# A change to a kernel

A Trainium2 kernel in raw Bass. Each change is traced through the code before it is run; then its result is given, and at the end why.

## The inputs

From the reference program:

~~~python
D_MODEL = 1024
BATCH = 1
SEQ = 256
DEPTH = 1
GRID_W = 64
N_MEM = 256
EPS = 1e-6
ATT_HEADS = 8
ATT_KV_HEADS = 2
ATT_HEAD_DIM = 64
ATT_WIDTH = ATT_HEADS * ATT_HEAD_DIM
KV_WIDTH = ATT_KV_HEADS * ATT_HEAD_DIM
ROPE_THETA = 10000.0
Q_BLOCK = 128
SGU_GROUPS = 4
SGU_WIDTH = 512
SGU_GROUP_CH = SGU_WIDTH // SGU_GROUPS
SGU_CHUNK = 128
IN_COLS = ATT_WIDTH + 2 * KV_WIDTH + 2 * SGU_WIDTH + 2 * D_MODEL
X_HEADS = 4
X_HEAD_DIM = 128
X_WIDTH = X_HEADS * X_HEAD_DIM
N_GROUPS = 4
EXPERTS_PER_GROUP = 4
N_EXPERTS = N_GROUPS * EXPERTS_PER_GROUP
TOP_K = 2
D_EXPERT = 512
DEPTH_2 = 2
N_MIXERS = 2
SB_HEADS = 16
SB_HEAD_DIM = D_MODEL // SB_HEADS
RET_HEADS = 8
RET_QK_DIM = D_MODEL // RET_HEADS
RET_V_DIM = 2 * RET_QK_DIM
RET_CHUNK = 128
ROPE_BASE = 10000.0
N_EXPERTS_2 = 16
EXPERTS_PER_GROUP_2 = N_EXPERTS_2 // N_GROUPS
D_EXPERT_2 = D_MODEL // 2
N_SB = (DEPTH_2 + 1) // 2
N_RET = DEPTH_2 // 2
DEEPNORM_ALPHA = (2 * DEPTH_2) ** 0.25
LN_EPS = 1e-5
def setup_inputs(seed=0):
    out = dict(first_inputs(seed))
    for name, value in second_inputs(seed + 1).items():
        if name != "x":
            out[name + "_2"] = value
    return out
def setup_inputs(seed=0):
    import zlib
    import numpy as np
    out = dict(_drawn_inputs(seed))
    spreads = {}
    factors = {'b_rg': 2.683, 'ret_gn_g_2': 8.0, 'router_b_2': 8.0}
    for name, (base, spread) in spreads.items():
        noise = np.random.default_rng([zlib.crc32(name.encode()), seed]).standard_normal(out[name].shape)
        drawn = base * np.exp(spread * noise) if base else spread * noise
        out[name] = __import__('jax').numpy.asarray(drawn.astype(out[name].dtype))
    for name, factor in factors.items():
        out[name] = (out[name] * factor).astype(out[name].dtype)
    return out
~~~

## The kernel

This version passes the check below. Parts that the changes do not touch are left out, as marked.

~~~python
from contextlib import ExitStack
import concourse.bass as bass
import numpy as np
from concourse import mybir
F32 = mybir.dt.float32
F32R = mybir.dt.float32r
I32 = mybir.dt.int32
U32 = mybir.dt.uint32
ALU = mybir.AluOpType
ACT = mybir.ActivationFunctionType
AX = mybir.AxisListType.X
P = 128
SEQ = 256
NT = SEQ // P
D = 1024
KC = D // P
# ... lines 17 to 23 stand in the diff
PER = 3
EPS_RMS = 1e-6
# ... lines 26 to 30 left out
C_ID, C_NEGU, C_NEG1, C_CAUSAL, C_NEGMASK, C_PREFIX, C_ONES, C_SLOT = [i * P for i in range(8)]
# ... lines 32 to 69 left out
def build(nc, A, out, stop, final_ready):
    ctx = ExitStack()
    def sb(name, shape, dt=F32):
        return ctx.enter_context(nc.sbuf_tensor(name, shape, dt))
    sems = {}
    def S(name):
        if name not in sems:
            sems[name] = ctx.enter_context(nc.semaphore(name))
        return sems[name]
# ... lines 79 to 81 left out
    WHI = sb("WHI", [P, QUARTERS, PAN // QUARTERS], F32R)
    WLO = sb("WLO", [P, QUARTERS, PAN // QUARTERS], F32R)
# ... lines 84 to 89 left out
    def slot(r):
        return ring_lo[:, r, :] if r < DRING else ring_hi[:, r - DRING, :]
# ... lines 92 to 110 left out
    AROW = sb("AROW", [P, 2, 512])
    MASK = sb("MASK", [P, 2, P], F32R)
    UNREAD = sb("UNREAD", [P, 1])
    SILC = sb("SILC", [P, KC, 32])
# ... lines 115 to 135 left out
    def cst(at, n=P, rows=slice(0, P)):
        return CST[rows, at:at + n]
# ... lines 138 to 145 left out
    def claim(pe, key, pool):
        b = POOLS[pool][turn[pool] % 4]
        turn[pool] += 1
        if uses[b]:
            pe.wait_ge(drained[b], uses[b])
        uses[b] += 1
        assert key not in where, key
        where[key] = (b, uses[b])
        return ps[:, b, :]
    def fill(ins, key):
        ins.then_inc(filled[where[key][0]], 1)
    def result(eng, key):
        b, k = where[key]
        eng.wait_ge(filled[b], k)
        return ps[:, b, :]
# ... lines 161 to 169 left out
    ada = [A["ada_w_2"][s // 2, s % 2] for s in range(4)]
    w_in, w_ckv, sbw, rtw = A["w_in"][0], A["w_ckv"][0], A["sb_w_in_2"][0], A["ret_w_in_2"][0]
    stream = [(("ckv", j), k8(w_ckv, 512 * j)) for j in range(2)]
    IN = [("q", 0, 512), ("kv", 512, 256), ("su", 768, 512), ("sv", 1280, 512), ("ga0", 1792, 512),
# ... lines 174 to 181 stand in the diff
    stream += [(("cq", 0), k8(A["w_cq"][0], 0)), (("co", 0), k4(A["w_co"][0], 0))]
    stream += [(("moe", 0), None)]
    stream += [(("sb", j), k8(sbw, 512 * j)) for j in range(6)]
    stream += [(("sb_out", j), k4(A["sb_w_out_2"][0], 512 * j)) for j in range(2)]
    stream += [(("moe", 1), None)]
    stream += [(("ret", j), k8(rtw, 512 * j)) for j in range(12)]
    stream += [(("ret_out", j), k4(A["ret_w_out_2"][0], 512 * j)) for j in range(4)]
# ... lines 189 to 191 left out
    stream = [x for key, src in stream for x in [(key, src)] + ada_panels(ADA_AFTER.get(key, ()))]
    if stop:
        last = max(i for i, (key, _) in enumerate(stream) if key[0] == stop[0] and (len(stop) == 1 or key[1] == stop[1]))
        stream = stream[:last + 1]
    DIRECT = ("ada",)
    place, count, user, turn_d = {}, [0] * RING, [None] * RING, 0
    split_no = {}
    last_split = None
    for key, src in stream:
        for j in range(1 if src else PER * NE):
# ... lines 202 to 210 left out
            place[key, j] = (r, count[r], before)
            user[r] = (key, j)
        if src and key[0] not in DIRECT:
            split_no[key] = len(split_no)
            last_split = key
# ... lines 216 to 222 stand in the diff
        assert taken[progress[0]] == key, (taken[progress[0]], key)
        progress[0] += 1
        r, landed_at, _ = place[key, 0]
        pe.wait_ge(landed[r], landed_at)
        w = stream[order.index(key)][1][1]
        return slot(r)[:, 0:w].rearrange("p (c n) -> p c n", n=n)
# ... lines 229 to 241 left out
    SU, SV = zv(1536, NT, 512), zv(2560, NT, 512)
# ... lines 243 to 284 left out
    def _(pe):
        def mm(o, l, r, start, stop):
            return nc.tensor.matmul(o, l, r, start=start, stop=stop, skip_group_check=True)
# ... lines 288 to 299 left out
        def quarters(key, n):
            assert taken[progress[0]] == key, (taken[progress[0]], key)
            progress[0] += 1
            size = stream[order.index(key)][1][1] // QUARTERS
            for q in range(QUARTERS):
                pe.wait_ge(S("lo_split"), QUARTERS * split_no[key] + q + 1)
# ... lines 306 to 313 left out
        def project(key, n=512):
# ... lines 315 to 340 left out
        def out_project(key, panels, at=0):
# ... lines 342 to 366 left out
        def ada_flush():
            if pending:
                n = pending.pop()
                read(pe, ("ada", n))
                o = claim(pe, ("adac", n), "A")
                for f in range(4):
                    ins = mm(o[:, f:f + 1], AROW[:, 0, f * P:(f + 1) * P], cst(C_PICK, 1), True, True)
                fill(ins, ("adac", n))
        def ada_panel(n):
            ada_flush()
            w = panel(pe, ("ada", n), 512)
            if n == 0:
                pe.wait_ge(S("silu_c"), 1)
            o = claim(pe, ("ada", n), "A")
            for c in range(KC):
                g = 32 * (c % 4)
                ins = mm(o[g:g + 32, :], SILC[:, c, :], w[:, c, :], c < 4, c >= 4)
# ... lines 384 to 395 stand in the diff
                pe.wait_ge(drained[b], uses[b])
            for _ in range(n):
# ... lines 398 to 400 left out
        for i in range(2):
            o = claim(pe, ("vec", i), "B")
# ... lines 403 to 420 left out
        for nme, _, w in IN:
# ... lines 422 to 508 left out
        def moe(L):
# ... lines 510 to 522 left out
            acc = [claim(pe, ("y", L, i), "A") for i in range(4)]
# ... lines 524 to 529 left out
            mm(acc[3], YH[0][:, 0:P], YH[0], True, False).then_inc(m(L, "x_gu"), 1)
# ... lines 531 to 540 left out
            def gather(a, done):
# ... lines 542 to 549 left out
                ins.then_inc(done, 1)
            def gate_up(a, wg, wu, done):
# ... lines 552 to 554 left out
                ins.then_inc(done, 1)
            def turn_h(a, done):
# ... lines 557 to 559 left out
                ins.then_inc(done, 1)
            def down(a, wd, done):
# ... lines 562 to 564 left out
                ins.then_inc(done, 1)
# ... lines 566 to 574 left out
            def expert(e, i, a, first, final):
# ... lines 576 to 582 left out
                for j in range(2):
                    pe.wait_ge(landed[s[j]], 16 * i + at[j])
# ... lines 585 to 597 left out
                pe.wait_ge(landed[s[2]], 16 * i + at[2])
# ... lines 599 to 634 left out
        if ("sb", 0) in order:
            pe.wait_ge(S("x_ready"), 1)
            transposes("sbx", lambda t, c: X[:, t, c * P:(c + 1) * P], KC)
            keep_warm(4)
# ... lines 639 to 649 stand in the diff
            gate_rows(0)
            def logits(key, h, pool, stop):
                o = claim(pe, key, pool)
                r = half_rows(h)
                mm(o[:, 0:256], SKT[r, h // 2, 0:P], SQT[r, h // 2, :], True, stop)
# ... lines 655 to 662 stand in the diff
            def accumulate(h):
                pe.wait_ge(S("sp"), h + 1)
                o = ps[:, where[("z2", h)][0], :]
                e = SE[:, h, :]
                mm(o[:, 0:256], cst(C_NEGU), e[:, 0:256], False, False)
                mm(o[:, 256:384], cst(C_NEGU), e[:, 256:384], False, False)
                mm(o[:, 128:256], cst(C_NEG1), e[:, 256:384], False, False)
# ... lines 670 to 693 left out
        if ("ret", 0) in order:
            pe.wait_ge(S("x_ready"), 3)
            transposes("rx", lambda t, c: X[:, t, c * P:(c + 1) * P], KC)
            keep_warm(4)
# ... lines 698 to 713 stand in the diff
            for j in range(4, 8):
                for t in range(NT):
                    read(pe, (("ret", j), t))
            def ret_scores(h):
                o = claim(pe, ("rs", h), "B")
                mm(o[:, 0:256], RKT[:, h, 0:P], RQT[:, h, :], True, False)
                fill(mm(o[:, 256:384], RKT[:, h, P:SEQ], RQT[:, h, P:SEQ], False, True), ("rs", h))
            def ret_values(h):
                read(pe, ("rs", h))
                o = claim(pe, ("rv", h), "A")
# ... lines 724 to 726 left out
                fill(mm(o[:, 256:512], s[:, 256:384], RV[:, 1, 256 * h:256 * h + 256], False, True), ("rv", h))
            ret_scores(0)
# ... lines 729 to 735 stand in the diff
            transposes("ro", lambda t, c: RG[:, t, c * P:(c + 1) * P], 16)
            turned("ro", 16)
            out_project("ret_out", 4)
# ... lines 739 to 744 left out
    def _(sp):
        blocks_done = [None]
        def wait_expert_read(L, e, j):
            if j == 0:
                sp.wait_ge(m(L, "table"), 1)
                blocks_done[0] = sp.value_load(TBL[0:1, L, 2, bass.ds(e, 1)], min_val=1, max_val=48)
            done = blocks_done[0]
            wait_expert(sp, L, "gu" if j < 2 else "y", e + 1)
            sp.wait_ge(m(L, "x_gu" if j < 2 else "xdone"), done)
        def wait_slot(key, j):
            before = place[key, j][2]
            if before is None:
                return
# ... lines 758 to 765 stand in the diff
                sp.wait_ge(*freed_by[old])
        def load(r, src, size):
            sp.dma_start(slot(r)[:, 0:size].rearrange("p (c n) -> p c n", n=src.shape[2]), src).then_inc(landed[r], 16)
# ... lines 769 to 771 left out
        sp.dma_start(MEM, A["mem"][0].rearrange("(t p) d -> p t d", p=P)).then_inc(S("mem_in"), 16)
        sp.dma_start(CST[:, :], A["cst"]).then_inc(S("cst_in"), 16)
        sp.wait_ge(S("vec_in"), 16 * 8)
        for key, src in stream:
            if key == ("ckv", 1):
                sp.dma_start(X[:, :, :], A["x"][0].rearrange("(t p) d -> p t d", p=P)).then_inc(S("x_in"), 16)
# ... lines 778 to 791 left out
        sp.wait_ge(S("x_ready"), final_ready)
        sp.dma_start(out.rearrange("o (t p) d -> p (o t) d", p=P), X[:, :, :]).then_inc(S("stored"), 16)
        sp.wait_ge(S("stored"), 16)
# ... lines 795 to 807 left out
    def _(act):
# ... lines 809 to 836 left out
        splits = [0]
        def split_next(key):
            n = splits[0]
            assert split_keys[n] == key, (key, split_keys[n])
            splits[0] += 1
            r, landed_at, _ = place[key, 0]
            act.wait_ge(landed[r], landed_at)
            size = stream[order.index(key)][1][1] // QUARTERS
            for q in range(QUARTERS):
                if n and q < QUARTERS - 1:
                    act.wait_ge(S("quarter_read"), (QUARTERS - 1) * (n - 1) + q + 1)
                elif n:
                    act.wait_ge(*freed_by[split_keys[n - 1]])
                nc.scalar.activation(WHI[:, q, 0:size], slot(r)[:, q * size:(q + 1) * size], Copy).then_inc(S("hi_split"), 1)
        def turn_split(key, chunks, at=0):
# ... lines 852 to 863 left out
        def move(key, dst, src=slice(0, 512), func=Copy, **k):
# ... lines 865 to 875 left out
        nc.scalar.activation(MASK[:, 1, :], cst(C_NEGMASK), Copy).then_inc(S("mask_ready"), 1)
        nc.scalar.activation(SILC[:, :, :], bc(VT[:, 0, V_C:V_C + 8], [8, 32], 2), ACT.Silu).then_inc(S("silu_c"), 1)
# ... lines 878 to 892 left out
        for t in range(NT):
            o = result(act, (("in", "kv"), t))
            nc.scalar.activation(GV[:, t, :], o[:, 128:256], Copy)
            drain(nc.scalar.activation(QK5[:, t, 512:640], o[:, 0:128], Copy), (("in", "kv"), t))
        for nme, v, after in (("su", SU, "sv"), ("sv", SV, "ga0")):
            split_next(("in", after))
            for t in range(NT):
                move((("in", nme), t), v[:, t, :], func=ACT.Gelu_apprx_tanh)
        for nme, v, h, after in (("ga0", GA, 0, "ga1"), ("ga1", GA, 1, "gb0"), ("gb0", GBT, 0, "gb1"), ("gb1", GBT, 1, None)):
            if after:
# ... lines 903 to 908 stand in the diff
            move(("ada", n), AROW[:, 0, :])
        def attention(tag, heads, scale, fillers):
            def exps(h):
                act.wait_ge(S(f"{tag}_max"), h + 1)
                if h >= 2:
                    result(act, (tag, "p", h - 2))
                o = result(act, (tag, "s", h))
# ... lines 916 to 920 left out
            for h in range(heads):
                if h + 1 < heads:
                    exps(h + 1)
                if h < len(fillers):
                    ada_copy(fillers[h])
                if h >= 2:
# ... lines 927 to 933 stand in the diff
        turn_split("mg", KC)
# ... lines 935 to 944 stand in the diff
        def moe(L):
# ... lines 946 to 960 left out
            def swt_out(a, done):
                nc.scalar.activation(SELT_[a], ps[:, B_TR, 0:SEQ], Copy)
                nc.scalar.activation(WSLOT[a], ps[:, B_TR, SEQ:SEQ + 1], Copy).then_inc(done, 1)
            def silu(a, done):
                nc.scalar.activation(SG[a][CAP:P, :], ps[0:CAP, B_GU, :], ACT.Silu).then_inc(done, 1)
            def ht_out(a, done):
                nc.scalar.activation(HT[a].rearrange("p c s -> p (c s)"), ps[:, B_GU, 0:SEQ], Copy).then_inc(done, 1)
            def yh_out(a, done):
                nc.scalar.activation(YH[a], ps[:, B_Y, :], Copy, scale=WSLOT[a]).then_inc(done, 1)
# ... lines 970 to 1010 left out
        if ("sb", 0) in order:
            act.wait_ge(S("ada_set"), 1)
            result(act, ("y", 0, 3))
            split_next(("sb", 0))
            turn_split("sbx", KC)
            for j in range(4):
                split_next(("sb", j + 1))
                for f in range(2):
                    q = 4 * (j % 2) + 2 * f
                    move((("sb", j), f), halves((SQT if j < 2 else SKT)[:, q:q + 2, :]), scale=(ATT_SCALE if j < 2 else 1.0))
# ... lines 1021 to 1035 stand in the diff
                nc.scalar.activation(g, g, ACT.Ln, bias=1.0).then_inc(S("log1p"), 1)
# ... lines 1037 to 1043 stand in the diff
        if ("ret", 0) in order:
            act.wait_ge(S("ada_set"), 3)
            result(act, ("y", 1, 3))
            split_next(("ret", 0))
            turn_split("rx", KC)
            for j in range(4):
# ... lines 1050 to 1058 stand in the diff
            turn_out("rk", KC, lambda c: RKT[:, c, :])
            for j in range(6, 8):
                split_next(("ret", j + 1))
# ... lines 1062 to 1073 stand in the diff
        if NLAYER > 2:
            moe(2)
    norms = []
    @block.vector
    def _(dve):
        V = nc.vector
        chain = [0]
        def link(ins):
            chain[0] += 1
            ins.then_inc(S("dve"), 1)
            dve.wait_ge(S("dve"), chain[0])
        def power(n, par):
            norms.append((n, par))
        def rstd(k):
            dve.wait_ge(S("rstd"), k)
        def moments(x, width, eps, rms, par=0):
            k = max(1, width // 512)
            for t in range(NT):
                for i in range(k):
                    w = width // k
                    ins = V.bn_stats(ST[:, par, t, i, :], x(t)[:, i * w:(i + 1) * w])
            link(ins)
            for t in range(NT):
                ins = V.bn_aggr(MV[:, par, t, :], ST[:, par, t, 0:k, :])
            link(ins)
            mean, var = MV[:, par, :, 0], MV[:, par, :, 1]
            if rms:
                link(V.tensor_tensor(MS[:, par, 0:NT], mean, mean, ALU.mult))
                ins = V.scalar_tensor_tensor(out=MS[:, par, 0:NT], in0=MS[:, par, 0:NT], scalar=eps, in1=var, op0=ALU.add, op1=ALU.add)
            else:
                ins = V.tensor_scalar(MS[:, par, 0:NT], var, eps, None, ALU.add)
            ins.then_inc(S("square"), 1)
            power(NT, par)
            return len(norms)
        def rms_to(dst, x, done):
# ... lines 1109 to 1111 left out
            ins.then_inc(done, 1)
# ... lines 1113 to 1126 left out
        def turn_split(key, chunks, at=0):
            scale, shift = TURN.get(key, (None, None))
            for j in range((chunks + 1) // 2):
# ... lines 1130 to 1132 left out
                if shift:
# ... lines 1134 to 1137 left out
                    drain(V.tensor_tensor(HTL[:, both, :], hT[:, both, :], HTH[:, both, :].bitcast(F32), ALU.subtract), (key, j))
                    continue
                for c in (2 * j, 2 * j + 1):
                    i = o[:, (c % 2) * SEQ:(c % 2) * SEQ + SEQ]
                    hi, lo = high(at + c).bitcast(F32), low(at + c)
                    if scale:
                        ins = V.scalar_tensor_tensor(out=lo, in0=i, scalar=scale(c), in1=hi, op0=ALU.mult, op1=ALU.subtract)
# ... lines 1145 to 1150 stand in the diff
            drain(V.tensor_tensor(HTL[rows, c, :], o[rows, 0:SEQ], HTH[rows, c, :].bitcast(F32), ALU.subtract), key)
        dve.wait_ge(S("mem_in"), 16)
        rms_to(MEMN, MEM, S("xn_ready"))
        for i, r in enumerate((60, 96)):
            o = result(dve, ("vec", i))
# ... lines 1156 to 1163 stand in the diff
        dve.wait_ge(S("pos_in"), 16)
        dve.wait_ge(S("cst_in"), 16)
        link(V.tensor_copy(POSF[:, :], POS[:, :]))
        link(V.tensor_tensor(ANG.rearrange("p (t i) -> p t i", t=NT), bc(POSF[:, :], [NT, 64], 2), bc(cst(C_INVF, 64), [NT, 64], 1), ALU.mult))
        V.tensor_scalar(KK[:, 0, :], ANG, 1.0 / (2 * np.pi), 0.25, ALU.mult, ALU.add)
        link(V.tensor_scalar(KK[:, 1, :], ANG, 1.0 / (2 * np.pi), None, ALU.mult))
        magic = 1.5 * 2.0 ** 23
        link(V.tensor_scalar(KK, KK, magic, None, ALU.add))
        link(V.tensor_scalar(KK, KK, magic, None, ALU.subtract))
        link(V.scalar_tensor_tensor(out=RR, in0=KK, scalar=-6.28125, in1=bc(ANG, [2, 128], 1), op0=ALU.mult, op1=ALU.add))
# ... lines 1174 to 1179 stand in the diff
            if n % 6 == 5:
# ... lines 1181 to 1207 stand in the diff
        link(ins)
        link(V.tensor_tensor(QK5, QK5, bc(GQK[:, :, :].rearrange("p h d -> p (h d)"), [NT, 640], 1), ALU.mult))
# ... lines 1210 to 1215 stand in the diff
            t1 = TMP[:, 0, 0:320].rearrange("p (h i) -> p h i", i=32)
            t2 = TMP[:, 1, 0:320].rearrange("p (h i) -> p h i", i=32)
            for o, c1, c2, op in ((rot[:, t, :, :, 0], cos, sin, ALU.subtract), (rot[:, t, :, :, 1], sin, cos, ALU.add)):
# ... lines 1219 to 1221 left out
        for t in range(NT):
            for r in range(2):
# ... lines 1224 to 1236 stand in the diff
                o = result(dve, (tag, "s", h))
# ... lines 1238 to 1263 left out
        for t in range(NT):
            read(dve, (("in", "su"), t))
            o = result(dve, ("sgu", t))
            for g in range(4):
                v = SU[:, t, g * P:(g + 1) * P]
# ... lines 1269 to 1279 stand in the diff
                v, g = GBT[:, t, 512 * h:512 * h + 512], GA[:, t, 512 * h:512 * h + 512]
                drain(V.tensor_tensor(v, result(dve, ("sgu_out", "o", t, h)), v, ALU.mult), ("sgu_out", "o", t, h))
                read(dve, ("sgu_out", "o", t, h))
# ... lines 1283 to 1288 stand in the diff
                    v = X[:, t, 512 * h:512 * h + 512]
                    drain(V.tensor_tensor(v, result(dve, keys(t, h)), v, ALU.add), keys(t, h))
            for t in range(NT):
                for h in range(2):
                    read(dve, keys(t, h))
# ... lines 1294 to 1299 stand in the diff
            oh = RT[:, 160:192].rearrange("p (t e) -> p t e", t=NT)
            em = RT[:, 192:224].rearrange("p (t e) -> p t e", t=NT)
            link(V.tensor_tensor(oh, bc(cst(C_GRP, 16), [NT, 16], 1), gidx.broadcast_to([P, NT, 16]), ALU.is_equal))
            link(V.tensor_tensor(em, logits, oh, ALU.mult))
            link(V.tensor_scalar(oh, oh, BIG, -BIG, ALU.mult, ALU.add))
            link(V.tensor_tensor(em, em, oh, ALU.add))
# ... lines 1306 to 1308 left out
            V.tensor_tensor(RT[:, 224:226], v8[:, :, 1], v8[:, :, 0], ALU.subtract).then_inc(m(L, "rt1"), 1)
# ... lines 1310 to 1313 left out
        def moe(L):
# ... lines 1315 to 1325 left out
            drain(V.tensor_tensor(lg, o, bc((BR1 if L == 0 else BR2)[:, :], [NT, nr], 1), ALU.add), ("route", L))
# ... lines 1327 to 1332 left out
            else:
# ... lines 1334 to 1337 left out
                V.tensor_tensor(pr, lg, l8[:, :, 0:1].broadcast_to([P, NT, 16]), ALU.subtract).then_inc(m(L, "rt0"), 1)
# ... lines 1339 to 1354 left out
            if L == 0:
                ex = RT[:, 128:136].rearrange("p (t e) -> p t e", t=NT)
                V.tensor_tensor(ex, lg[:, :, 0:4], g8[:, :, 0:1].broadcast_to([P, NT, 4]), ALU.subtract).then_inc(m(L, "rt0"), 1)
# ... lines 1358 to 1367 left out
            V.tensor_tensor(SELT, o1, o2, ALU.add).then_inc(m(L, "chosen"), 1)
# ... lines 1369 to 1382 left out
            drain(V.tensor_scalar(RANK, RANK, -1.0, None, ALU.add), ("rank", L))
# ... lines 1384 to 1390 left out
            def choose(a, rank, e, done):
# ... lines 1392 to 1394 left out
                ins.then_inc(done, 1)
            def ranks(e):
                return lambda t: RANK[:, t, bass.ds(e, 1)]
            def xe_out(a, done, mid, at):
                xg = ps[:, B_XG, :].rearrange("p (c s) -> p c s", s=CAP)
                gs_ = gain.unsqueeze(2).broadcast_to([P, KC, CAP])
                if shift is None:
                    V.tensor_tensor(XE[a], xg, gs_, ALU.mult).then_inc(done, 1)
# ... lines 1403 to 1405 left out
                V.tensor_tensor(XE[a], XE[a], shift.unsqueeze(2).broadcast_to([P, KC, CAP]), ALU.add).then_inc(done, 1)
            def hidden(a, done):
                V.tensor_tensor(HH[a][CAP:P, :], ps[CAP:P, B_GU, :], SG[a][CAP:P, :], ALU.mult).then_inc(done, 1)
            def yl_out(a, done):
                V.scalar_tensor_tensor(out=YL[a], in0=ps[:, B_Y, :], scalar=WSLOT[a], in1=YH[a].bitcast(F32),
                                       op0=ALU.mult, op1=ALU.subtract).then_inc(done, 1)
            def expert(e, a, build_next, final):
# ... lines 1413 to 1427 left out
                with dve.If(nb > 0):
                    with dve.Fori(0, nb) as j:
                        V.tensor_tensor(RKX.unsqueeze(2), RANK[:, :, bass.ds(e, 1)], CST[:, bass.ds(C_OFF + j, 1)].unsqueeze(1).broadcast_to([P, NT, 1]), ALU.subtract).then_inc(m(L, "x_rk"), 1)
# ... lines 1431 to 1463 left out
        def deepnorm(keys, s, k):
            for h in range(2):
                read(dve, ("gate", s, h))
            for t in range(NT):
                for h in range(2):
                    o = result(dve, keys(t, h))
                    tmp = SM[:, :, :].rearrange("p a b -> p (a b)")[:, 0:512]
                    drain(V.tensor_tensor(tmp, o, GB[:, 512 * h:512 * h + 512], ALU.mult), keys(t, h))
# ... lines 1472 to 1485 left out
        if NLAYER > 0:
            moe(0)
            residual(lambda t, h: ("y", 0, 2 * t + h))
            rstd(moments(lambda t: X[:, t, :], D, EPS_RMS, True))
# ... lines 1490 to 1493 left out
            ins.then_inc(S("x_ready"), 1)
# ... lines 1495 to 1501 stand in the diff
                e = SE[:, h, :]
                link(V.scalar_tensor_tensor(out=e, in0=o[:, 0:384], scalar=0.0, in1=e, op0=ALU.max, op1=ALU.add))
                d = e.rearrange("p (b q) -> p b q", b=3)[:, 0:3:2, :]
# ... lines 1505 to 1529 stand in the diff
                    for t in range(NT):
                        read(dve, (("ret", 2 * n + j), t))
# ... lines 1532 to 1537 stand in the diff
                    a2 = RT2[:, t, :].rearrange("p (h i) -> p h i", i=64)
                    V.tensor_tensor(a1, x1, cos, ALU.mult)
                    link(V.tensor_tensor(a2, x2, sin, ALU.mult))
                    link(V.tensor_tensor(y[:, t, :, 0:64], a1, a2, ALU.subtract))
                    V.tensor_tensor(a1, x2, cos, ALU.mult)
                    link(V.tensor_tensor(a2, x1, sin, ALU.mult))
                    ins = V.tensor_tensor(y[:, t, :, 64:128], a1, a2, ALU.add)
                    if n == 1 and t == 1:
# ... lines 1546 to 1562 stand in the diff
                if h >= 2:
                    result(dve, ("rv", h - 2))
                o = result(dve, ("rs", h))
                drain(V.tensor_tensor(SM[:, h % 2, :], o[:, 0:384], DM[:, 384 * h:384 * h + 384], ALU.mult), ("rs", h))
            def stats(h):
                o = result(dve, ("rv", h))
# ... lines 1569 to 1587 left out
            for h in range(8):
# ... lines 1589 to 1598 stand in the diff
            deepnorm(lambda t, h: ("y", 2, 2 * t + h), 3, 4)
# ... lines 1600 to 1602 left out
    def _(pool):
# ... lines 1604 to 1610 stand in the diff
                return
            done[0] += 1
            width, par = norms[n]
            pool.wait_ge(S("square"), n + 1)
            nc.gpsimd.tensor_tensor(RS[:, par, 0:width], MS[:, par, 0:width], NEGH[:, 0:width], ALU.pow).then_inc(S("rstd"), 1)
            if n + 1 in RELOADS:
                i = RELOADS.index(n + 1)
                pool.wait_ge(S("x_ready"), i + 1)
                g, b = A["ln_g_2"][i // 2, i % 2], A["ln_b_2"][i // 2, i % 2]
                pool.dma_start(LNG[:, 0, :], g.partition_broadcast(P)).then_inc(S("gains_in"), 16)
# ... lines 1621 to 1660 stand in the diff
NAMES = ['x', 'mem', 'g_mix', 'w_in', 'g_q', 'g_k', 'w_att_out', 'sgu_ln_g', 'sgu_ln_b', 'w_s', 'b_s', 'w_sgu_out', 'w_out',
# ... lines 1662 to 1665 left out
FINAL = {None: 5, ('co',): 1, ('moe', 0): 1, ('sb_out',): 2, ('moe', 1): 3, ('ret_out',): 4}
def kernel(**inputs):
# ... lines 1668 to 1672 left out
    for name, a in given:
        arrays[f"in_{name}"] = a
        A[name] = nc.dram_tensor(f"in_{name}", a.shape, mybir.dt.from_np(a.dtype), kind="ExternalInput").ap()
# ... lines 1676 to 1679 left out
~~~

## The check

Each version is built for the chip and then run in the instruction-level simulator with its race detector on. The run must end, and the outputs must be finite and agree with the reference within bounds. A version can fail by a data race, a semaphore race, a deadlock, NaN or inf, wrong values, a read of memory that it has not written, or a refusal by the build. The simulator fills memory that was never written with NaN and refuses most reads of bytes that still belong to an earlier tile.

## Change 1, to the kernel above

~~~diff
--- before.py
+++ after.py
@@ -17,7 +17,7 @@
 PAN = 4096
 RING = 6
 DRING = 3
-ADA_PE = 12
+ADA_PE = 24
 QUARTERS = 4
 CAP = 64
 NE = 16
@@ -174,8 +174,7 @@
           ("ga1", 2304, 512), ("gb0", 2816, 512), ("gb1", 3328, 512)]
     def ada_panels(ns):
         return [(("ada", n), k8(ada[n // 6], 512 * (n % 6))) for n in ns]
-    ADA_AFTER = {("in", "gb1"): range(8), ("cq", 0): range(8, 12), ("sb", 1): (12,), ("sb", 2): (13,), ("sb", 3): (14,), ("sb", 4): (15,), ("sb", 5): (16, 17),
-                 ("ret", 1): (18,), ("ret", 2): (19,), ("ret", 6): (20,), ("ret", 7): (21,), ("ret", 8): (22,), ("ret", 9): (23,)}
+    ADA_AFTER = {("att_out", 0): range(8), ("co", 0): range(8, 12), ("sb_out", 0): range(12, 18), ("ret_out", 0): range(18, 24)}
     stream += [(("in", n), k8(w_in, c0, w)) for n, c0, w in IN]
     stream += [(("att_out", 0), k4(A["w_att_out"][0], 0)), (("sgu_out", 0), k4(A["w_sgu_out"][0], 0))]
     stream += [(("w_out", j), k4(A["w_out"][0], 512 * j)) for j in range(2)]
@@ -216,7 +215,7 @@
     split_keys = list(split_no)
     order = [key for key, _ in stream]
     progress = [0]
-    taken = [key for key in order if key[0] != "ada" or key[1] < ADA_PE]
+    taken = [k for key in order if key[0] != "ada" for k in [("ada", n) for n in ADA_AFTER.get(key, ())] + [key]]
     freed_by, op_reads = {}, [0]
     landed = [S(f"landed{r}") for r in range(RING)]
     def panel(pe, key, n):
@@ -384,12 +383,6 @@
             fill(ins, ("ada", n))
             released(("ada", n), ("ada", n))
             pending.append(n)
-        def ada_turn(n):
-            pe.wait_ge(S("ada_acc"), n + 1 - ADA_PE)
-            o = claim(pe, ("adac", n), "B")
-            for f in range(4):
-                ins = mm(o[:, f:f + 1], AROW[:, n % 2, f * P:(f + 1) * P], cst(C_ONES, 1), True, True)
-            fill(ins, ("adac", n))
         def keep_warm(n):
             b = POOLS["B"][turn["B"] % 4]
             if uses[b]:
@@ -639,11 +632,8 @@
             turned("sbx", KC)
             for j in range(4):
                 project_T(("sb", j))
-                if j >= 2:
-                    ada_turn(10 + j)
             for j in range(4, 6):
                 project(("sb", j))
-                ada_turn(10 + j)
             for j in range(4):
                 for f in range(2):
                     read(pe, (("sb", j), f))
@@ -655,8 +645,9 @@
                 fill(mm(o[:, 256:384], SKT[r, h // 2, P:SEQ], SQT[r, h // 2, P:SEQ], False, stop), key)
             for h in range(16):
                 logits(("z1", h), h, "B", True)
-                if h in (7, 11):
-                    ada_turn(15 + h // 4)
+                if h in (5, 7, 9, 11, 13, 15):
+                    ada_panel(12 + (h - 5) // 2)
+            ada_flush()
             for j in range(4, 6):
                 for t in range(NT):
                     read(pe, (("sb", j), t))
@@ -698,16 +689,11 @@
             turned("rx", KC)
             for j in range(6):
                 project(("ret", j))
-                if j in (1, 3):
-                    ada_turn(18 + j // 2)
             pe.wait_ge(S("ret_roped"), 1)
             transposes("rq", lambda t, c: RQ[:, t, c * P:(c + 1) * P], KC)
             transposes("rk", lambda t, c: RK[:, t, c * P:(c + 1) * P], KC)
-            ada_turn(20)
             for j in range(6, 12):
                 project(("ret", j))
-                if 7 <= j <= 9:
-                    ada_turn(14 + j)
             turned("rq", KC)
             turned("rk", KC)
             gate_rows(2)
@@ -729,7 +715,10 @@
             for h in range(8):
                 if h < 7:
                     ret_scores(h + 1)
+                if h < 6:
+                    ada_panel(18 + h)
                 ret_values(h)
+            ada_flush()
             for h in range(8):
                 read(pe, ("rv", h))
             pe.wait_ge(S("ret_gated"), 1)
@@ -758,8 +747,6 @@
             old, k = before
             if old[0] == "moe":
                 wait_expert_read(old[1], k // PER, k % PER)
-            elif old[0] == "ada" and old[1] >= ADA_PE:
-                sp.wait_ge(S("ada_acc"), old[1] + 1 - ADA_PE)
             elif old in split_no and place[key, j][0] < DRING:
                 sp.wait_ge(S("lo_split"), QUARTERS * (split_no[old] + 1))
             else:
@@ -903,6 +890,7 @@
                 split_next(("in", after))
             for t in range(NT):
                 move((("in", nme), t), v[:, t, 512 * h:512 * h + 512], func=ACT.Sigmoid)
+        split_next(("att_out", 0))
         turn_out("gq", 4, lambda c: GQT[:, c, :])
         turn_out("gk", 2, lambda c: GKT[:, c, :])
         def ada_copy(n):
@@ -927,7 +915,6 @@
                     result(act, (tag, "v", h - 2))
                 move((tag, "p", h), probT_buf[tag][h % 2])
         attention("g", 8, ATT_SCALE, list(range(8)))
-        split_next(("att_out", 0))
         turn_split("sg", 4, 4)
         split_next(("sgu_out", 0))
         split_next(("w_out", 0))
@@ -935,10 +922,10 @@
         split_next(("w_out", 1))
         split_next(("cq", 0))
         turn_split("xc", KC)
+        split_next(("co", 0))
         for f in range(2):
             move((("cq", 0), f), halves(CQT[:, 2 * f:2 * f + 2, :]))
         attention("c", 4, X_SCALE, list(range(8, 12)))
-        split_next(("co", 0))
         def gate_out(s):
             for h in range(2):
                 move(("gate", s, h), GB[:, h * 512:(h + 1) * 512])
@@ -1021,15 +1008,20 @@
             for j in range(4, 6):
                 if j == 4:
                     split_next(("sb", 5))
+                else:
+                    split_next(("sb_out", 0))
                 for t in range(NT):
                     move((("sb", j), t), SBV[:, t, 512 * (j - 4):512 * (j - 3)])
             gate_out(0)
             for h in range(16):
                 move(("z1", h), SE[:, h, :], slice(0, 384), ACT.Abs)
+                if h in (7, 9, 11, 13, 15):
+                    ada_copy(12 + (h - 7) // 2)
                 if h % 4 == 3:
                     read(act, ("z1", h))
                     g = SE[:, h - 3:h + 1, :]
                     nc.scalar.activation(g, g, ACT.Exp, scale=-1.0).then_inc(S("exp_abs"), 1)
+            ada_copy(17)
             for q in range(4):
                 act.wait_ge(S("exp_abs"), q + 1)
                 g = SE[:, 4 * q:4 * q + 4, :]
@@ -1037,7 +1029,6 @@
             for h in range(16):
                 act.wait_ge(S("logit"), h + 1)
                 move(("z2", h), SE[:, h, :], slice(0, 384), ACT.Exp)
-            split_next(("sb_out", 0))
             split_next(("sb_out", 1))
         if NLAYER > 1:
             moe(1)
@@ -1050,9 +1041,11 @@
                 split_next(("ret", j + 1))
                 for t in range(NT):
                     move((("ret", j), t), (RQRAW if j < 2 else RKRAW)[:, t, 512 * (j % 2):512 * (j % 2) + 512])
+            split_next(("ret", 5))
             act.wait_ge(S("ret_roped"), 1)
             for j in range(4, 6):
-                split_next(("ret", j + 1))
+                if j == 5:
+                    split_next(("ret", 6))
                 for t in range(NT):
                     move((("ret", j), t), RV[:, t, 512 * (j - 4):512 * (j - 3)])
             turn_out("rq", KC, lambda c: RQT[:, c, :])
@@ -1062,12 +1055,12 @@
                 for t in range(NT):
                     move((("ret", j), t), RV[:, t, 512 * (j - 4):512 * (j - 3)])
             for j in range(8, 12):
-                if j < 11:
-                    split_next(("ret", j + 1))
+                split_next(("ret", j + 1) if j < 11 else ("ret_out", 0))
                 for t in range(NT):
                     move((("ret", j), t), RG[:, t, 512 * (j - 8):512 * (j - 7)], func=ACT.Silu)
             gate_out(2)
-            split_next(("ret_out", 0))
+            for n in range(18, 24):
+                ada_copy(n)
             turn_split("ro", 16)
             for j in range(1, 4):
                 split_next(("ret_out", j))
@@ -1145,6 +1138,17 @@
                     else:
                         ins = V.tensor_tensor(lo, i, hi, ALU.subtract)
                 drain(ins, (key, j))
+        splits = [0]
+        def split_low(key, q0=0, q1=QUARTERS):
+            n = splits[0]
+            assert split_keys[n] == key, (key, split_keys[n])
+            splits[0] += q1 == QUARTERS
+            r = place[key, 0][0]
+            size = stream[order.index(key)][1][1] // QUARTERS
+            for q in range(q0, q1):
+                dve.wait_ge(S("hi_split"), QUARTERS * n + q + 1)
+                V.tensor_tensor(WLO[:, q, 0:size], slot(r)[:, q * size:(q + 1) * size],
+                                WHI[:, q, 0:size].bitcast(F32), ALU.subtract).then_inc(S("lo_split"), 1)
         def split_values(key, rows, c):
             o = result(dve, key)
             link(V.tensor_copy(HTH[rows, c, :], o[rows, 0:SEQ]))
@@ -1156,8 +1160,11 @@
             drain(V.tensor_copy(VT[:, i, 0:r], o[:, 0:r]), ("vec", i))
         read(dve, ("vec", 0))
         turn_split("mem", KC)
+        split_low(("ckv", 0))
         dve.wait_ge(S("x_in"), 16)
         rms_to(XN, X, S("xn_ready"))
+        split_low(("ckv", 1))
+        split_low(("in", "q"))
         turn_split("x", KC)
         o = result(dve, ("ws", 0))
         drain(V.tensor_copy(WST[:, :, :].rearrange("p g q -> p (g q)"), o), ("ws", 0))
@@ -1174,6 +1181,8 @@
         link(V.scalar_tensor_tensor(out=RR, in0=KK, scalar=-(2 * np.pi - 6.28125), in1=RR, op0=ALU.mult, op1=ALU.add))
         link(V.tensor_scalar(RR[:, 0, :], RR[:, 0, :], np.pi / 2, None, ALU.add))
         V.tensor_scalar(RR, RR, 3.1415925, -3.1415925, ALU.min, ALU.max).then_inc(S("angles"), 1)
+        split_low(("in", "kv"))
+        split_low(("in", "su"))
         def ada_sum(n):
             o = result(dve, ("adac", n))
             drain(V.tensor_tensor(ADA[:, 4 * n:4 * n + 4], o[:, 0:4], VT[:, 1, 4 * n:4 * n + 4], ALU.add), ("adac", n))
@@ -1181,27 +1190,17 @@
                 read(dve, ("adac", n))
                 v = ADA[:, 4 * n - 12:4 * n + 4]
                 V.tensor_scalar(v, v, 1.0, None, ALU.add).then_inc(S("ada_set"), 1)
-        def ada_dot(n):
-            r, landed_at, _ = place[("ada", n), 0]
-            dve.wait_ge(landed[r], landed_at)
-            if n >= ADA_PE + 2:
-                result(dve, ("adac", n - 2))
-            w = slot(r).rearrange("p (c n) -> p c n", n=512)
-            acc = AROW[:, n % 2, :]
-            ins = V.tensor_scalar(acc, w[:, 0, :], SILC[:, 0, 0:1], None, ALU.mult)
-            for c in range(1, KC):
-                link(ins)
-                ins = V.scalar_tensor_tensor(out=acc, in0=w[:, c, :], scalar=SILC[:, c, 0:1], in1=acc, op0=ALU.mult, op1=ALU.add)
-            ins.then_inc(S("ada_acc"), 1)
         dve.wait_ge(S("small_in"), 16 * 10)
         for t in range(NT):
             read(dve, (("in", "q"), t))
             read(dve, (("in", "kv"), t))
         qk4 = QK5.rearrange("p t (h d) -> p t h d", d=64)
+        split_low(("in", "sv"), 0, 2)
         link(V.tensor_tensor(R5, QK5, QK5, ALU.mult))
         link(V.tensor_reduce(MS[:, 1, 0:20].rearrange("p (t h) -> p t h", t=NT), R5.rearrange("p t (h d) -> p t h d", d=64), AX, ALU.add))
         V.tensor_scalar(MS[:, 1, 0:20], MS[:, 1, 0:20], 1.0 / 64, EPS_RMS, ALU.mult, ALU.add).then_inc(S("square"), 1)
         power(20, 1)
+        split_low(("in", "sv"), 2, 4)
         rstd(len(norms))
         for t in range(NT):
             ins = V.tensor_tensor(qk4[:, t], qk4[:, t], bc(RS[:, 1, 10 * t:10 * t + 10], [10, 64], 2), ALU.mult)
@@ -1210,6 +1209,7 @@
         pairs = QK5.rearrange("p t (h i two) -> p t h i two", two=2, i=32)
         rot = R5.rearrange("p t (h i two) -> p t h i two", two=2, i=32)
         for t in range(NT):
+            split_low(("in", "ga0"), 2 * t, 2 * t + 2)
             cos = bc(cst(C_ROPE + 64 * t, 32), [10, 32], 1)
             sin = bc(cst(C_ROPE + 64 * t + 32, 32), [10, 32], 1)
             x0, x1 = pairs[:, t, :, :, 0], pairs[:, t, :, :, 1]
@@ -1224,13 +1224,18 @@
                 kd = KD[:, t, :].rearrange("p (v r d) -> p v r d", v=2, r=2)
                 ins = V.tensor_copy(kd[:, :, r, :], R5[:, t, 512:640].rearrange("p (v d) -> p v d", v=2))
         ins.then_inc(S("qk_roped"), 1)
+        split_low(("in", "ga1"))
         for t in range(NT):
             read(dve, (("in", "sv"), t))
-        rstd(moments(lambda t: SV[:, t, :], 512, EPS_RMS, False))
+        sv_norm = moments(lambda t: SV[:, t, :], 512, EPS_RMS, False)
+        split_low(("in", "gb0"))
+        rstd(sv_norm)
         for t in range(NT):
+            split_low(("in", "gb1"), 2 * t, 2 * t + 2)
             link(V.tensor_scalar(SV[:, t, :], SV[:, t, :], MV[:, 0, t, 0:1], RS[:, 0, t:t + 1], ALU.subtract, ALU.mult))
             link(V.tensor_tensor(SV[:, t, :], SV[:, t, :], SGB[:, 0, :], ALU.mult))
             V.tensor_tensor(SV[:, t, :], SV[:, t, :], SGB[:, 1, :], ALU.add).then_inc(S("sv_normed"), 1)
+        split_low(("att_out", 0))
         turn_out("gq", 4, lambda c: GQT[:, c, :])
         def attention(tag, heads, scale, fillers, out_rows):
             def maxima(h):
@@ -1269,11 +1274,13 @@
                 ins = V.scalar_tensor_tensor(out=v, in0=o[:, g * P:(g + 1) * P], scalar=VT[:, 0, V_BS + g:V_BS + g + 1], in1=v, op0=ALU.add, op1=ALU.mult)
             drain(ins, ("sgu", t))
         turn_split("sg", 4, 4)
+        split_low(("sgu_out", 0))
         for t in range(NT):
             for h in range(2):
                 read(dve, (("in", f"ga{h}"), t))
                 v = GA[:, t, 512 * h:512 * h + 512]
                 drain(V.tensor_tensor(v, result(dve, ("att_out", "o", t, h)), v, ALU.mult), ("att_out", "o", t, h))
+        split_low(("w_out", 0))
         for t in range(NT):
             for h in range(2):
                 read(dve, (("in", f"gb{h}"), t))
@@ -1283,6 +1290,8 @@
                 read(dve, ("att_out", "o", t, h))
                 V.tensor_tensor(g, g, v, ALU.add).then_inc(S("merged"), 1)
         turn_split("mg", KC)
+        split_low(("w_out", 1))
+        split_low(("cq", 0))
         def residual(keys):
             for t in range(NT):
                 for h in range(2):
@@ -1294,6 +1303,7 @@
         residual(lambda t, h: ("w_out", "o", t, h))
         rms_to(XN, X, S("xn_ready"))
         turn_split("xc", KC)
+        split_low(("co", 0))
         attention("c", 4, X_SCALE, list(range(8, 12)), lambda h: (slice(0, P), h))
         residual(lambda t, h: ("co", "o", t, h))
         def top_two(L, logits, gidx):
@@ -1495,7 +1505,11 @@
             dve.wait_ge(S("x_ready"), 1)
         if ("sb", 0) in order:
             diag(0)
+            split_low(("sb", 0))
             turn_split("sbx", KC)
+            for j in range(1, 6):
+                split_low(("sb", j))
+            split_low(("sb_out", 0))
             def weights(h):
                 dve.wait_ge(S("log1p"), 4)
                 o = result(dve, ("z2", h))
@@ -1505,25 +1519,24 @@
                 V.tensor_tensor(d, d, bc(cst(C_CAUSAL), [2, P], 1), ALU.mult).then_inc(S("sp"), 1)
             def values_out(h):
                 split_values(("sv", h), half_rows(h), h // 2)
-            dve.wait_ge(S("silu_c"), 1)
-            ada_dot(12)
-            for n in range(13, 18):
-                ada_dot(n)
-                ada_sum(n - 1)
-            ada_sum(17)
+            for n in range(12, 18):
+                ada_sum(n)
             for h in range(16):
                 weights(h)
                 if h >= 2:
                     values_out(h - 2)
             values_out(14)
             values_out(15)
+            split_low(("sb_out", 1))
             deepnorm(lambda t, h: ("sb_out", "o", t, h), 0, 1)
         if NLAYER > 1:
             moe(1)
             deepnorm(lambda t, h: ("y", 1, 2 * t + h), 1, 2)
         if ("ret", 0) in order:
+            split_low(("ret", 0))
             turn_split("rx", KC)
-            ada_dot(18)
+            for j in range(1, 4):
+                split_low(("ret", j))
             dve.wait_ge(S("cos_sin"), 1)
             for n, (raw, dst) in enumerate(((RQRAW, RQ), (RKRAW, RK))):
                 for j in range(2):
@@ -1532,6 +1545,7 @@
                 x = raw.rearrange("p t (h d) -> p t h d", d=P)
                 y = dst.rearrange("p t (h d) -> p t h d", d=P)
                 for t in range(NT):
+                    split_low(("ret", 4 + n), 2 * t, 2 * t + 2)
                     cos, sin = (bc(CS2[:, i, t, :], [8, 64], 1) for i in range(2))
                     x1, x2 = x[:, t, :, 0:64], x[:, t, :, 64:128]
                     a1 = RT1[:, t, :].rearrange("p (h i) -> p h i", i=64)
@@ -1546,17 +1560,12 @@
                         ins.then_inc(S("ret_roped"), 1)
                     else:
                         link(ins)
-                if n == 0:
-                    ada_dot(19)
-                    ada_sum(18)
-            ada_dot(20)
-            ada_sum(19)
+            split_low(("ret", 6))
             turn_out("rq", KC, lambda c: RQT[:, c, :])
             turn_out("rk", KC, lambda c: RKT[:, c, :])
-            for n in range(21, 24):
-                ada_dot(n)
-                ada_sum(n - 1)
-            ada_sum(23)
+            for j in range(7, 12):
+                split_low(("ret", j))
+            split_low(("ret_out", 0))
             diag(2)
             dve.wait_ge(S("decay_in"), 16)
             def decayed(h):
@@ -1589,10 +1598,14 @@
                 if h < 7:
                     decayed(h + 1)
                 k_[h] = stats(h)
+                if 1 <= h <= 6:
+                    ada_sum(17 + h)
                 if h >= 1:
                     gated(h - 1, k_[h - 1])
             gated(7, k_[7])
             turn_split("ro", 16)
+            for j in range(1, 4):
+                split_low(("ret_out", j))
             deepnorm(lambda t, h: ("ret_out", "o", t, h), 2, 3)
         if NLAYER > 2:
             moe(2)
@@ -1604,7 +1617,7 @@
         nc.gpsimd.memset(NEGH[:, :], -0.5).then_inc(S("neg_half"), 1)
         pool.wait_ge(S("neg_half"), 1)
         pool.dma_start(LNG[:, 0, :], A["g_final"].partition_broadcast(P)).then_inc(S("gains_in"), 16)
-        done, splits = [0], [0]
+        done = [0]
         def norm():
             n = done[0]
             if n >= len(norms):
@@ -1621,40 +1634,8 @@
                 pool.dma_start(LNG[:, 1, :], b.partition_broadcast(P)).then_inc(S("gains_in"), 16)
                 if i == 0:
                     pool.dma_start(DM[:, :], A["decay"]).then_inc(S("decay_in"), 16)
-        def split_low(*keys):
-            for key in keys:
-                n = splits[0]
-                if n >= len(split_keys):
-                    return
-                assert split_keys[n] == key, (key, split_keys[n])
-                splits[0] += 1
-                r = place[key, 0][0]
-                size = stream[order.index(key)][1][1] // QUARTERS
-                for q in range(QUARTERS):
-                    pool.wait_ge(S("hi_split"), QUARTERS * n + q + 1)
-                    nc.gpsimd.tensor_tensor(WLO[:, q, 0:size], slot(r)[:, q * size:(q + 1) * size],
-                                            WHI[:, q, 0:size].bitcast(F32), ALU.subtract).then_inc(S("lo_split"), 1)
-        norm()
-        split_low(("ckv", 0))
-        norm()
-        split_low(("ckv", 1), ("in", "q"), ("in", "kv"), ("in", "su"))
-        norm()
-        split_low(("in", "sv"), ("in", "ga0"), ("in", "ga1"))
-        norm()
-        split_low(("in", "gb0"), ("in", "gb1"), ("att_out", 0), ("sgu_out", 0), ("w_out", 0), ("w_out", 1))
-        norm()
-        split_low(("cq", 0), ("co", 0))
-        norm()
-        norm()
-        split_low(*[("sb", j) for j in range(6)], ("sb_out", 0), ("sb_out", 1))
-        norm()
-        norm()
-        split_low(*[("ret", j) for j in range(12)])
-        for h in range(8):
+        for n in range(len(norms)):
             norm()
-        split_low(*[("ret_out", j) for j in range(4)])
-        norm()
-        norm()
         pool.wait_ge(S("gains_in"), 16)
     ctx.close()
 RELOADS = [7, 8, 9, 18]
~~~

### Trace

1. The diff, hunk by hunk.
- `ADA_PE` 12→24. `ADA_AFTER` puts ada 0-7 after att_out, 8-11 after co, 12-17 after sb_out 0, 18-23 after ret_out 0. `taken` lists each ada group before its key.
- PE: `ada_turn` goes. `ada_panel(12..17)` enters the z1 loop and `ada_panel(18..23)` the ret head loop, each with an `ada_flush`. These touch pool A, AROW row 0 and SILC.
- SP: the `ada_acc` branch goes.
- ACT: `split_next` moves earlier for att_out, co, sb_out 0, ret 5 and ret_out 0; `ada_copy` is added for 12-23.
- DVE: gains `split_low` (WLO, `hi_split`, `lo_split`); `ada_dot` goes; `ada_sum` moves.
- Pool: loses the splits and gains `for n in range(len(norms))`.

2. Panel order. The stream now reads gb1, att_out, ada 0-7, sgu_out, while `taken` reads gb1, ada 0-7, att_out. For sb: z1 with h = 5, 7, 9, 11, 13, 15 gives `12 + (h - 5) // 2` = 12..17, before sb_out. For ret: `18 + h`, h = 0..5, gives 18..23, before `out_project("ret_out", 4)`. The assertion in `panel` agrees. SP loads att_out, co, sb_out 0 and ret_out 0 ahead of their ada groups. Their slots are freed by `lo_split`, which does not need PE's use of those groups, so the in-order load queue makes no cycle there. The slot choice is in left-out lines.

3. Split order. `split_keys` is stream order without ada and moe. DVE calls: ckv 0, ckv 1, q, kv, su, sv (0-2, 2-4), ga0 (two halves), ga1, gb0, gb1 (two halves), att_out, sgu_out, w_out 0, w_out 1, cq, co, sb 0-5, sb_out 0-1, ret 0-3, ret 4 and 5 (halves by t), ret 6, ret 7-11, ret_out 0-3. That equals the list. `splits[0] += q1 == QUARTERS` advances only on the second half, so half calls wait 4n+1, 4n+2, then 4n+3, 4n+4. The printed ACT calls have the same order; lines 878 to 892, with the first ones, are left out.

4. WLO hazards. Could DVE overwrite a quarter that PE still reads? DVE waits `hi_split` of split n, quarter q. ACT raises it only after `quarter_read` of split n-1, or `freed_by` for the last quarter. That chain covers WLO if the PE signal follows its WLO reads, as it had to for the Pool writer. `lo_split` still has one incrementing engine and the same 4 per split, so SP's `QUARTERS * (split_no[old] + 1)` holds.

5. Operand legality. The subtract takes slot(r) and `WHI[...].bitcast(F32)`, both SBUF from partition 0, so the different-quadrant hang that the Trainium skill's VectorE page describes does not arise. The output is F32R, as in DVE's HTL subtract. The operation has no in-place operand, the quarters of one split are different, and the chain of step 4 stands between one split and the next, so no `link` is needed. Between a `link` and its consumer the added instruction touches only WLO.

6. Does DVE, now in one queue, close a cycle in the first projections? `split_low(("in", "sv"), 0, 2)` follows the reads of the drained q and kv; kv's low part was made earlier. ACT splits sv before moving su, needing su quarters read; su's low part is already issued. ga0, ga1, gb0 and gb1 each follow the panel before them, and ACT alone drains those outputs. Pool's norms 3 and 4 wait on `square` alone. att_out is split by both engines before `turn_out("gq")`. The ACT order around turning x is in the left-out lines.

7. Merge and cross attention. ACT: sg, sgu_out, w_out 0, mg, w_out 1, cq, xc, co. DVE: sg, sgu_out, att_out drains, w_out 0, sgu_out drains, mg, w_out 1, cq, residual, xc, co. Splitting w_out 0 needs sgu_out read by PE, and DVE has drained att_out's outputs by then. Splitting cq needs w_out 1 read, not its outputs drained. Splitting co needs cq read; its low part precedes the residual. All close.

8. The sb phase. DVE emits the low parts of sb 1-5 and sb_out 0 without needing PE results of its own. ACT drains sb 3 before it splits sb 5, and sb 4 before it splits sb_out 0, so PE has banks for sb 5. Then z1: at h = 5 PE claims ada 12; at h = 7 `ada_flush` reads ada 12. ACT copies 12 after moving z1 7, and PE issued logits 7 first. At h = 9: flush 13, copy 13 after z1 9. At h = 15: flush 16, copy 16 at h = 15. The final flush waits `ada_copy(17)`, which follows the ACT loop. Pool A goes ada12, adac12, ada13, adac13, then ada14 on ada12's bank, and DVE is already at `ada_sum(12)`. `weights(0)` waits `log1p`, later on ACT. No cycle.

9. AROW row 0 has no explicit wait in `ada_copy`. Can copy 13 overwrite bytes that adac 12 reads? Copy 13 waits for filled ada 13. Those matmuls follow adac 12 on PE, and the Trainium skill's TensorE page says matmuls complete in program order. The wait therefore covers it. SILC is already ordered by `silu_c` at n = 0.

10. The ret projections. DVE needs `hi_split` of ret 5 before `ret_roped`, while ACT waits for `ret_roped` before moving ret 4. Is that a cycle? ACT now has `split_next(("ret", 5))` above that wait. It needs ret 4 read by PE, whose banks come from outputs ACT has moved (ret 0-3). DVE's ret 4 quarters come with n = 0, after reading ret 0 and 1, whose low parts came earlier. So DVE reaches `ret_roped`. Then ACT moves ret 4, splits ret 6 and moves ret 5; DVE does ret 6 and then both turn rq, rk. ret 7-11 and ret_out 0 depend on ACT and PE alone; diag(2) follows, then PE's gates.

11. The ret heads, pool A by turn: ada18(0), rv0(1), adac18(2), ada19(3), rv1(0), adac19(1), ada20(2), rv2(3), adac20(0), ada21(1), rv3(2), adac21(3), ada22(0), rv4(1), adac22(2), ada23(3), rv5(0), rv6(1), rv7(2), adac23(3). DVE at h: decayed(h+1), stats(h), ada_sum(17+h), gated(h-1).
- First: adac19 takes rv0's bank. Taking the drain at its latest, in gated(0), DVE h = 1 needs rs2, rv1 and adac18, all issued before.
- Middle: adac21 waits for rv2, drained at h = 3 after rv3 and adac20, both earlier. adac22 waits for rv3, drained at h = 4 after rv4 and adac21, also earlier.
- rv6 waits for rv4, drained by gated(4) at h = 5 after rv5 and adac22, earlier.
- Last: DVE h = 6 runs decayed(7), stats(6), then waits adac23, which PE issues only after rv7. rv7 needs decayed(7), already past, and adac22's bank, drained at h = 5. So adac23 is issued and gated(5) follows.
Each claim's wait is met. ACT meanwhile only copies 18-23. The start turn only rotates the bank names.

12. Values and counts. `ada_set` rises at n = 5, 11, 17, 23, so 2 is already set and `ada_set` 3 precedes ret. Section 3's ADA columns (18-23) are complete before DVE leaves the ret loop, ahead of moe(2). SP's `freed_by[old]` now covers ada 12-23 through `released`. Pool's norm order and the RELOADS waits are unchanged.

13. Weighing. The riskiest new access is pool A shared by ada, adac and rv, with `ada_sum(23)` waiting across PE's last two heads; decayed(7) standing ahead of it in DVE's h = 6 closes it. The second is ret 5 before `ret_roped`, closed by the moved `split_next(("ret", 5))`. What stays open is the left-out ACT order around ckv and x and the slot placement. No printed line gives a fault, so a pass is forecast, with deadlock as the main alternative.

Verdict before the run: it passes the check (chance of passing: 78 in 100).

### Result

The version passed the check. It also gave the right result on a Trainium2 chip.

## Why change 1 passed

A near version deadlocked:

~~~text
DeadlockException: Deadlock detected!
simulate(): machine quiescent with 57 timeline(s) still parked — deadlock:
  core 0 I-11846: parked on SemWait { wait: SyncWait { sync_type: semaphore, id: 200, ant_name: Some("hi_split"), wait_mode: sem_ge_imm, wait_value: Some(117), wait_reg: None }, receive_overhead_ns: 7 }
  core 0 I-12946: parked on SemWait { wait: SyncWait { sync_type: semaphore, id: 230, ant_name: Some("square"), wait_mode: sem_ge_imm, wait_value: Some(10), wait_reg: None }, receive_overhead_ns: 35 }
[cut]
~~~

From that version to this one:

~~~diff
--- before.py
+++ after.py
@@ -1042,7 +1042,9 @@
                 for t in range(NT):
                     move((("ret", j), t), (RQRAW if j < 2 else RKRAW)[:, t, 512 * (j % 2):512 * (j % 2) + 512])
+            split_next(("ret", 5))
             act.wait_ge(S("ret_roped"), 1)
             for j in range(4, 6):
-                split_next(("ret", j + 1))
+                if j == 5:
+                    split_next(("ret", 6))
                 for t in range(NT):
                     move((("ret", j), t), RV[:, t, 512 * (j - 4):512 * (j - 3)])
~~~

The easiest place to break is the ret phase, where DVE has taken over the low halves from Pool. DVE calls `split_low(("ret", 4 + n), 2 * t, 2 * t + 2)` inside the rope loops, before the increment of `ret_roped`. ACT alone raises `hi_split`, and ACT waits with `act.wait_ge(S("ret_roped"), 1)`. The added `split_next(("ret", 5))` stands above that wait, so the high quarters of ret 5 come first; they need PE's reads of ret 4, whose low quarters DVE makes at n = 0.

The near version split ret 5 at j = 4, below the wait. Counted from `("ckv", 0)` as split 0, `("ret", 5)` is split 29, so its first quarter waits for 4 × 29 + 1 = 117, exactly the parked `hi_split` wait. DVE, the likely owner of that timeline, could not reach `ret_roped`, and ACT could not reach the split. The `square` wait for 10 is likely Pool's next norm, held behind DVE.

The rule comes from the code: each queue runs its waits in order, so what DVE needs before signalling must precede ACT's wait for that signal. The kernel before the change was protected because Pool, not DVE, waited for `hi_split`.

The trace in hindsight. The forecast was right. Step 10 decided it: it found the `ret_roped` cycle and closed it with the moved `split_next(("ret", 5))`, the line the near version lacks. The recount agrees for step 3's split order and step 11's bank rotation, where adac23 falls on bank 3 and waits only for ada23. Steps 2 and 6 left slot choice and the first ACT splits to left-out lines; step 5's F32R type of HTL is also not printed. The pass settles the doubt about slots and early order for the simulated run, and the separate chip run gave the right result.

To carry over. When split work moves onto an engine that also signals another engine, check that every split it awaits before the signal is issued above the other engine's wait for that signal, quarter by quarter.
